# A change to a kernel

A Trainium2 kernel in raw Bass. Each change is traced through the code before it is run; then its result is given, and at the end why.

## The inputs

From the reference program:

~~~python
D_MODEL = 1024
BATCH = 1
SEQ = 1024
DEPTH = 1
MLA_HEADS = 8
MLA_NOPE = 64
MLA_ROPE = 32
MLA_V = 64
MLA_Q_RANK = 256
MLA_KV_RANK = 128
ROPE_THETA = 10000.0
DIFF_HEADS = 4
DIFF_HEAD_DIM = 64
DIFF_V = 2 * DIFF_HEAD_DIM
T5_BUCKETS = 32
T5_MAX_DIST = 128
N_EXPERTS = 32
TOP_K = 4
D_EXPERT = 1024
SWIGLU_LIMIT = 7.0
SWIGLU_ALPHA = 1.702
Q_BLOCK = 128
EXPERT_BLOCK = 128
NORM_EPS = 1e-5
NEG_INF = -1e30
OFF_KV = MLA_Q_RANK
OFF_DQ = OFF_KV + MLA_KV_RANK + MLA_ROPE
OFF_DK = OFF_DQ + DIFF_HEADS * 2 * DIFF_HEAD_DIM
OFF_DV = OFF_DK + DIFF_HEADS * 2 * DIFF_HEAD_DIM
OFF_GATE = OFF_DV + DIFF_HEADS * DIFF_V
IN_TOTAL = OFF_GATE + 2 * D_MODEL
IN_SPLITS = (OFF_KV, OFF_DQ, OFF_DK, OFF_DV, OFF_GATE)
kernel_name = "hybrid_mla_diffattn_t5_moe"
_drawn_inputs = setup_inputs
def setup_inputs(seed: int = 0) -> dict:
    key = jax.random.key(seed)
    ks = jax.random.split(key, 24)
    f32 = jnp.float32
    def nrm(k, shape, scale):
        return jax.random.normal(k, shape, f32) * scale
    mla_q_out = MLA_HEADS * (MLA_NOPE + MLA_ROPE)
    mla_kv_out = MLA_HEADS * (MLA_NOPE + MLA_V)
    x = jax.random.normal(ks[0], (BATCH, SEQ, D_MODEL), f32)
    offset = jax.random.randint(ks[1], (BATCH, 1), 0, 4096, dtype=jnp.int32)
    positions = (offset + jnp.arange(SEQ, dtype=jnp.int32)[None, :]).astype(jnp.int32)
    return {
        "x": x,
        "positions": positions,
        "norm_mix": 1.0 + nrm(ks[2], (DEPTH, D_MODEL), 0.02),
        "w_in": nrm(ks[3], (DEPTH, D_MODEL, IN_TOTAL), D_MODEL ** -0.5),
        "mla_q_norm": 1.0 + nrm(ks[4], (DEPTH, MLA_Q_RANK), 0.02),
        "w_q_b": nrm(ks[5], (DEPTH, MLA_Q_RANK, mla_q_out), MLA_Q_RANK ** -0.5),
        "mla_kv_norm": 1.0 + nrm(ks[6], (DEPTH, MLA_KV_RANK), 0.02),
        "w_kv_b": nrm(ks[7], (DEPTH, MLA_KV_RANK, mla_kv_out), MLA_KV_RANK ** -0.5),
        "diff_lambda": nrm(ks[8], (DEPTH, 4, DIFF_HEAD_DIM), 0.1),
        "diff_subln": 1.0 + nrm(ks[9], (DEPTH, DIFF_V), 0.02),
        "rel_bias": nrm(ks[10], (T5_BUCKETS, DIFF_HEADS), 0.5),
        "w_up_mla": nrm(ks[11], (DEPTH, MLA_HEADS * MLA_V, D_MODEL), (MLA_HEADS * MLA_V) ** -0.5),
        "w_up_diff": nrm(ks[12], (DEPTH, DIFF_HEADS * DIFF_V, D_MODEL), (DIFF_HEADS * DIFF_V) ** -0.5),
        "w_out": nrm(ks[13], (DEPTH, D_MODEL, D_MODEL), D_MODEL ** -0.5),
        "norm_ffn": 1.0 + nrm(ks[14], (DEPTH, D_MODEL), 0.02),
        "w_router": nrm(ks[15], (DEPTH, D_MODEL, N_EXPERTS), D_MODEL ** -0.5),
        "b_router": nrm(ks[16], (DEPTH, N_EXPERTS), 0.01),
        "w1": nrm(ks[17], (DEPTH, N_EXPERTS, D_MODEL, 2 * D_EXPERT), D_MODEL ** -0.5),
        "b1": nrm(ks[18], (DEPTH, N_EXPERTS, 2 * D_EXPERT), 0.02),
        "w2": nrm(ks[19], (DEPTH, N_EXPERTS, D_EXPERT, D_MODEL), D_EXPERT ** -0.5),
        "b2": nrm(ks[20], (DEPTH, N_EXPERTS, D_MODEL), 0.02),
        "norm_final": 1.0 + nrm(ks[21], (D_MODEL,), 0.02),
    }
def setup_inputs(seed=0):
    import zlib
    import numpy as np
    out = dict(_drawn_inputs(seed))
    spreads = {}
    factors = {'mla_q_norm': 4.626,
     'mla_kv_norm': 4.683,
     'b1': 16.43,
     'b2': 18.856,
     'norm_final': 20.755,
     'diff_subln': 16.491,
     'b_router': 3.928,
     'norm_ffn': 4.101}
    for name, (base, spread) in spreads.items():
        noise = np.random.default_rng([zlib.crc32(name.encode()), seed]).standard_normal(out[name].shape)
        drawn = base * np.exp(spread * noise) if base else spread * noise
        out[name] = __import__('jax').numpy.asarray(drawn.astype(out[name].dtype))
    for name, factor in factors.items():
        out[name] = (out[name] * factor).astype(out[name].dtype)
    return out
~~~

## The kernel

This version passes the check below. Parts that the changes do not touch are left out, as marked.

~~~python
from contextlib import ExitStack
import numpy as np
import concourse.bass as bass
from concourse import mybir
F32 = mybir.dt.float32
I32 = mybir.dt.int32
U32 = mybir.dt.uint32
ALU = mybir.AluOpType
ACT = mybir.ActivationFunctionType
AX = mybir.AxisListType.X
P = 128
SEQ = 1024
D = 1024
KT = D // P
TT = SEQ // P
HALF = 512
EPS = 1e-5
NEG = -1e30
MLA_HEADS, NOPE, ROPE, MLA_V = 8, 64, 32, 64
Q_RANK, KV_RANK = 256, 128
HEAD_QK = NOPE + ROPE
DIFF_HEADS, DIFF_DIM, DIFF_V = 4, 64, 128
# ... lines 23 to 25 left out
DIFF_SCALE = float(DIFF_DIM) ** -0.5
OFF_KV = Q_RANK
OFF_KR = OFF_KV + KV_RANK
OFF_DQ = OFF_KR + ROPE
OFF_DK = OFF_DQ + DIFF_HEADS * 2 * DIFF_DIM
# ... lines 31 to 54 left out
QK = R + 20480
PROB, PROB_T, ROT = R, R + 4096, R + 6144
QA, CKV, COS, SIN, KR, W_ST = 40960, 43008, 44032, 45056, 46080, 47104
# ... lines 58 to 64 left out
PICKED, MEMBER, EARLIER, PLACE, EXPERT_ROW, ENTRY, FILL, TRI, B_IN, ZERO = (
    43008, 44032, 44288, 44576, 44832, 45280, 45344, 45856, 46880, 49952)
ORDER = 10240
# ... lines 68 to 76 left out
    half = np.arange(0, ROPE, 2, dtype=np.float32) / np.float32(ROPE)
# ... lines 78 to 85 left out
        self.x, self.positions, self.norm_mix, self.w_in = a["x"], a["positions"], a["norm_mix"], a["w_in"]
# ... lines 87 to 93 left out
        self.pair_bias = a["pair_bias"]
class Since:
    def __init__(self, sem, count):
        self.sem, self.count = sem, count
class Chain:
    def __init__(self, eng, sem, base=0):
        self.eng, self.sem, self.n = eng, sem, base
# ... lines 101 to 104 left out
def segments(g, scope, which):
    sizes = [b - a for a, b in zip(SEGMENTS, SEGMENTS[1:] + (ARENA,))]
    for n in which:
        g.arena[n] = scope.enter_context(g.nc.sbuf_tensor(f"arena{n}_{g.generation}", [P, sizes[n]], F32))
    g.generation += 1
def parts(g, scope, n):
    g.parts = [scope.enter_context(g.nc.sbuf_tensor(f"parts{s}_{g.generation}", [P, 8 * SEQ], mybir.dt.float32r)) for s in range(n)]
    g.generation += 1
def setup(nc, ctx):
# ... lines 114 to 116 left out
    g.sem = lambda name: ctx.enter_context(nc.semaphore(name))
    g.banks = ctx.enter_context(nc.psum_tensor("banks", [P, 8 * HALF], F32))
    g.ident = g.sb("ident", [P, P])
    g.ones = g.sb("ones", [P, P])
    g.flip = g.sb("flip", [P, P])
    g.before = g.sb("before", [P, P])
# ... lines 123 to 130 left out
    g.lam = g.sb("lam", [P, 8])
    g.den = g.sb("den", [P, 64])
    g.ssq = g.sb("ssq", [P, 32])
    g.best, g.best_at = g.sb("best", [P, 8 * TT]), g.sb("best_at", [P, 8 * TT], U32)
    g.total = g.sb("total", [P, 1], I32)
    g.job_expert, g.job_place, g.job_count = (g.sb(n, [P, JOBS + 2], I32) for n in ("job_expert", "job_place", "job_count"))
    g.entries, g.rows = g.sb("entries", [P, (JOBS + 2) * 2 * JH]), g.sb("rows", [P, 2 * JH], I32)
    g.w_in = [g.sem(f"w_in{s}") for s in range(RING_SLOTS)]
# ... lines 139 to 143 left out
    g.general_dma, g.general_steps = g.sem("general_dma"), g.sem("general_steps")
# ... lines 145 to 149 left out
def at(g, off, n):
    for tensor, start in zip(g.arena, SEGMENTS):
        if start <= off and off + n <= start + tensor.shape[1]:
            return tensor[:, off - start:off - start + n]
    raise ValueError("a region lies across segments of the arena")
def tiled(g, off, a, n):
    return at(g, off, a * n).rearrange("p (a n) -> p a n", a=a)
def bank(g, b, n=1):
    return g.banks[:, b * HALF:(b + n) * HALF]
# ... lines 159 to 165 left out
    ht = tiled(g, HT, KT, SEQ)
    xs, hs = tiled(g, X_IN, 4, D), tiled(g, H_N, 2, D)
    total, root, inv = g.stat[:, 0:8], g.stat[:, 8:16], g.stat[:, 16:24]
# ... lines 169 to 230 left out
def stage_latents(g, io):
# ... lines 232 to 234 left out
    projected, lat_out, lat_sq, lat_sum, lat_root, lat_done = (
        g.sem(n) for n in ("projected", "lat_out", "lat_sq", "lat_sum", "lat_root", "lat_done"))
    row_made, row_out, row_moved, row_flipped, bias_made, bias_masked = (
        g.sem(n) for n in ("row_made", "row_out", "row_moved", "row_flipped", "bias_made", "bias_masked"))
    g.row_made, g.row_out = row_made, row_out
    value_made, value_out, angles, trig, steps = (
        g.sem(n) for n in ("value_made", "value_out", "angles", "trig", "latent_steps"))
    w_v = io.w_in.rearrange("(k p) n -> p k n", p=P)
    ht = tiled(g, HT, KT, SEQ)
    wst = at(g, W_ST, 4 * SEQ).rearrange("p (s k c) -> p s k c", s=4, k=KT)
# ... lines 245 to 249 left out
    rows = g.rope
# ... lines 251 to 257 left out
    bias_t = tiled(g, BIAS_T, DIFF_HEADS, 256)
    kr, rot = at(g, KR, SEQ)[NOPE:HEAD_QK], at(g, SQ, SEQ)[NOPE:HEAD_QK]
    toeplitz = nc.dram_tensor("bias_by_distance", (DIFF_HEADS, 384), F32).ap()
# ... lines 261 to 412 left out
    def end(i):
        return TT - 1 if general else i
    def late_before(u):
        return sum(end(w % TT) >= 4 for w in range(u))
# ... lines 417 to 428 left out
MLA_MASKS_IN = GENERAL_IN + TT * GENERAL_OUT
DIFF_BIASES_IN = MLA_MASKS_IN + 16 * TT * MLA_HEADS
# ... lines 431 to 451 left out
def make_pair_biases(g, dve):
    nc, v = g.nc, general_views(g)
    dve.wait_ge(g.general_dma, GENERAL_IN)
    first = Chain(dve, g.general_steps)
# ... lines 456 to 472 left out
def load_pair(g, io, sp, hp):
# ... lines 474 to 476 left out
    half = ROPE // 2
    for k in range(2):
        for to, step, col, n in ((0, NOPE, 0, NOPE), (2 * NOPE, ROPE, NOPE, ROPE),
                                 (2 * NOPE + 2 * ROPE, ROPE, NOPE + half, half),
                                 (2 * NOPE + 2 * ROPE + half, ROPE, NOPE, half)):
            dst = wq[:, k, (to // step) * step:(to // step + 2) * step].rearrange("p (j c) -> p j c", j=2)
            sp.dma_start(dst[:, :, to % step:to % step + n],
                         wq_v[:, k, bass.ds(2 * hp, 2), col:col + n]).then_inc(g.w_pair, 16)
    sp.dma_start(wk.rearrange("p (j c) -> p j c", j=2),
                 wk_v[:, bass.ds(2 * hp, 2), 0:NOPE]).then_inc(g.w_pair, 16)
def stage_mla(g, io):
    nc = g.nc
    w_pair = g.w_pair
    projected, qk_copied, q_rotated, rot_steps = (
        g.sem(n) for n in ("pair_projected", "qk_copied", "q_rotated", "rot_steps"))
# ... lines 492 to 497 stand in the diff
    wq = tiled(g, W_PAIR, 2, 256)
    wk = at(g, W_PAIR + 512, P)
    q_t = [at(g, QK + (2 * j) * SEQ, SEQ) for j in range(2)]
    k_t = [at(g, QK + (2 * j + 1) * SEQ, SEQ) for j in range(2)]
    prob, prob_t, rot = tiled(g, PROB, 2, SEQ), tiled(g, PROB_T, 2, SEQ), tiled(g, ROT, 2, SEQ)
    v, y = tiled(g, V_MLA, TT, HALF), tiled(g, Y_MLA, TT, HALF)
    neg_max, total, inv = g.den[:, 0:16], g.den[:, 16:32], g.den[:, 32:48]
    with nc.Block() as block:
        @block.sync
        def _(sp):
# ... lines 508 to 513 stand in the diff
                if not general:
                    pool.nop()
                    return
                move_pair_biases(g, io, pool)
                with pool.Fori(0, MLA_HEADS // 2) as hp:
                    for u in range(UNITS):
                        pool.wait_ge(scored, UNITS * hp + (u + 1))
                        pool.sem_inc(g.carried, 1)
                        pool.dma_start(mask[:, u % 2, :], io.pair_bias[0, (u % TT) * P:(u % TT + 1) * P, :]).then_inc(g.general_dma, 16)
                        pool.wait_ge(g.general_dma, MLA_MASKS_IN + 16 * (UNITS * hp + (u + 1)))
# ... lines 524 to 526 left out
        def _(pe):
            def attend(general):
                end, late_before = key_range(general)
                with pe.Fori(0, MLA_HEADS // 2) as hp:
                    base = UNITS * hp
# ... lines 532 to 543 left out
                    def score(u):
                        j, i = divmod(u, TT)
                        if u >= 2:
                            pe.wait_ge(exped, base + u - 1)
                        keys = (end(i) + 1) * P
                        for c in range(0, keys, HALF):
                            n = min(HALF, keys - c)
                            last = nc.tensor.matmul(bank(g, 2 * (u % 2) + c // HALF)[:, 0:n], q_t[j][0:HEAD_QK, i * P:(i + 1) * P],
                                                    k_t[j][0:HEAD_QK, c:c + n], start=True, stop=True)
                        last.then_inc(scored, 1)
                    def turn(u):
# ... lines 555 to 565 left out
                    def apply(u):
                        j, i = divmod(u, TT)
                        pe.wait_ge(pt_act, base + u + 1)
                        if end(i) >= 4:
                            pe.wait_ge(pt_dve, late_before(UNITS) * hp + (late_before(u) + 1))
                        pe.wait_ge(y_out, base + u + 1)
                        for kt in range(end(i) + 1):
                            last = nc.tensor.matmul(bank(g, 6 + u % 2)[:, 0:MLA_V], prob_t[:, u % 2, kt * P:(kt + 1) * P],
                                                    v[:, kt, bass.ds((2 * hp + j) * MLA_V, MLA_V)], start=(kt == 0), stop=(kt == end(i)))
                        last.then_inc(applied, 1)
# ... lines 576 to 587 left out
        def _(dve):
            nc.vector.tensor_copy(k_t[0][NOPE:HEAD_QK, :], at(g, KR, SEQ)[NOPE:HEAD_QK]).then_inc(q_rotated, 1)
            nc.vector.tensor_copy(k_t[1][NOPE:HEAD_QK, :], at(g, KR, SEQ)[NOPE:HEAD_QK]).then_inc(y_out, 2)
            def attend(general):
# ... lines 592 to 594 left out
                with dve.Fori(0, MLA_HEADS // 2) as hp:
# ... lines 596 to 614 left out
                    def copy_late(u):
                        j, i = divmod(u, TT)
                        if end(i) < 4:
                            return
                        dve.wait_ge(turned1, late_before(UNITS) * hp + (late_before(u) + 1))
                        nc.vector.tensor_copy(prob_t[:, u % 2, HALF:(end(i) + 1) * P], bank(g, 5)[:, 0:(end(i) - 3) * P]).then_inc(pt_dve, 1)
                    def store_y(u):
                        j, i = divmod(u, TT)
                        dve.wait_ge(applied, base + u + 1)
                        nc.vector.reciprocal(inv[:, u:u + 1], total[:, u:u + 1]).then_inc(inverted, 1)
                        dve.wait_ge(inverted, base + u + 1)
                        nc.vector.tensor_scalar(y[:, i, bass.ds((2 * hp + j) * MLA_V, MLA_V)], bank(g, 6 + u % 2)[:, 0:MLA_V],
                                                inv[:, u:u + 1], None, ALU.mult).then_inc(y_out, 1)
# ... lines 628 to 638 left out
        def _(act):
            def attend(general):
                end, late_before = key_range(general)
                with act.Fori(0, MLA_HEADS // 2) as hp:
                    base = UNITS * hp
# ... lines 644 to 646 left out
                    act.wait_ge(projected, 3 * hp + 3)
                    for j in range(2):
                        nc.scalar.activation(k_t[j][0:NOPE, :], bank(g, 4, 2)[j * NOPE:(j + 1) * NOPE], ACT.Copy,
                                             scale=MLA_SCALE).then_inc(qk_copied, 1)
                    def exp(u):
                        keys = (end(u % TT) + 1) * P
                        act.wait_ge(max_known, base + u + 1)
                        nc.scalar.activation(prob[:, u % 2, 0:keys], bank(g, 2 * (u % 2), 2)[:, 0:keys], ACT.Exp,
                                             bias=neg_max[:, u:u + 1], accum_out=total[:, u:u + 1]).then_inc(exped, 1)
                    def copy_early(u):
                        keys = min(HALF, (end(u % TT) + 1) * P)
                        act.wait_ge(turned0, base + u + 1)
                        nc.scalar.activation(prob_t[:, u % 2, 0:keys], bank(g, 4)[:, 0:keys], ACT.Copy).then_inc(pt_act, 1)
                    exp(0)
                    for u in range(UNITS):
                        if u + 1 < UNITS:
# ... lines 663 to 672 stand in the diff
    summed = g.sem("diff_summed")
# ... lines 674 to 696 stand in the diff
                if not general:
                    pool.nop()
                    return
                with pool.Fori(0, DIFF_HEADS) as h:
                    for i in range(TT):
                        pool.wait_ge(scored, HALVES * h + (2 * i + 1))
                        pool.sem_inc(g.carried, 1)
                        pool.dma_start(pair_bias[:, i % 2, :].unsqueeze(1), io.pair_bias.rearrange("h (i p) k -> p h i k", p=P)[:, bass.ds(h + 1, 1), i, :]).then_inc(g.general_dma, 16)
                        pool.wait_ge(g.general_dma, DIFF_BIASES_IN + 16 * (TT * h + (i + 1)))
                        pool.sem_inc(g.carried, 1)
            either(g, pool, bring_biases)
        @block.tensor
# ... lines 709 to 767 stand in the diff
            dve.wait_ge(lam_steps, 1)
            nc.vector.tensor_tensor(g.lam[:, 4:5], g.lam[:, 3:4], g.lam[:, 2:3], ALU.subtract).then_inc(lam_steps, 1)
            dve.wait_ge(lam_steps, 2)
            nc.vector.tensor_scalar(g.lam[:, 5:6], g.lam[:, 4:5], -LAMBDA_INIT, None, ALU.add).then_inc(lam_steps, 1)
            dve.wait_ge(lam_steps, 3)
# ... lines 773 to 862 stand in the diff
    return io.w_out.rearrange("(k p) n -> p k n", p=P)
def stage_merge(g, io):
    nc = g.nc
    sub_steps = g.sem("sub_steps")
    GAIN, ROOTED, INVERTED, NORMED, ALL_NORMED = 1, 2, 3, 4, 5
# ... lines 868 to 871 left out
    ht, yt = tiled(g, HT, KT, SEQ), tiled(g, Y_T, KT, SEQ)
    y_m, y_d = tiled(g, Y_MLA, TT, HALF), tiled(g, Y_DIFF, TT, HALF)
    h_hi, h_lo = (part[:, :].rearrange("p (k t) -> p k t", k=KT) for part in g.parts[0:2])
    w_parts = g.parts[2][:, :].rearrange("p (s c b k n) -> p s c b k n", s=2, c=2, b=2, k=KT)
# ... lines 876 to 878 left out
    w_in = io.w_in.rearrange("(k p) n -> p k n", p=P)
    w_um, w_ud = (a.rearrange("(k p) n -> p k n", p=P) for a in (io.w_up_mla, io.w_up_diff))
    with nc.Block() as block:
# ... lines 882 to 895 left out
        def _(pe):
            for n in range(16):
                a, h = divmod(n, 2)
                src = y_m if a < 4 else y_d
# ... lines 900 to 942 left out
            def high(s, rounds):
                act.wait_ge(w_tile[s], 64 * rounds + 64)
                nc.scalar.activation(w_parts[:, s, 0], at(g, W_MERGE + 3072 * s, 2 * SEQ).rearrange("p (b k n) -> p b k n", b=2, k=KT),
                                     ACT.Copy).then_inc(w_hi_ready, 1)
# ... lines 947 to 981 left out
            def low(f, s):
                dve.wait_ge(w_hi_ready, f + 1)
                nc.vector.tensor_tensor(w_parts[:, s, 1], at(g, W_MERGE + 3072 * s, 2 * SEQ).rearrange("p (b k n) -> p b k n", b=2, k=KT),
                                        w_parts[:, s, 0], ALU.subtract).then_inc(w_lo_ready, 1)
# ... lines 986 to 1025 left out
    made, added, squared, rooted, normed, turned, h2t_ready, scored, biased, chosen = (
        g.sem("out_" + n) for n in ("made", "added", "squared", "rooted", "normed", "turned", "h2t_ready", "scored", "biased", "chosen"))
# ... lines 1028 to 1040 left out
    entry, fill, zero = at(g, ENTRY, 2 * TK), at(g, FILL, 512), at(g, ZERO, D)
    total, root, inv = g.stat[:, 0:8], g.stat[:, 8:16], g.stat[:, 16:24]
# ... lines 1043 to 1088 left out
            def project(t):
                if t >= 2:
                    pe.wait_ge(added, t - 1)
                for c, ks, h in ((0, range(OUT_FIRST), 0), (0, range(OUT_FIRST), 1), (1, range(OUT_FIRST, KT), 0), (1, range(OUT_FIRST, KT), 1)):
                    if t == 0 and h == 0:
                        pe.wait_ge(w_out_in[c], 16)
                    for k in ks:
                        last = nc.tensor.matmul(bank(g, 2 * (t % 2) + h), merged[:, k, t * P:(t + 1) * P], w_out[:, k, h * HALF:(h + 1) * HALF],
                                                start=(k == 0), stop=(k == KT - 1))
                last.then_inc(made, 1)
            def turn(t):
                pe.wait_ge(normed, t + 1)
                if t >= 1:
                    pe.wait_ge(h2t_ready, t)
                for k in range(KT):
                    last = nc.tensor.transpose(bank(g, 4, 2)[:, k * P:(k + 1) * P], h2[:, t % 2, k * P:(k + 1) * P], g.ident[:, :])
                last.then_inc(turned, 1)
# ... lines 1106 to 1135 left out
            def exp(t):
                act.wait_ge(shifted, t + 1)
                tile = wts[:, t * TOP_K:(t + 1) * TOP_K]
                nc.scalar.activation(tile, tile, ACT.Exp).then_inc(exps, 1)
# ... lines 1140 to 1237 left out
    before, perm = at(g, ORDER + 256, JOBS)[0:JOBS], at(g, ORDER + 320, JOBS)[0:JOBS]
    turn, key_of = at(g, ORDER + 384, 1)[0:JOBS], at(g, ORDER + 400, 1)[0:JOBS]
# ... lines 1240 to 1367 left out
        src = io.w1.rearrange("e (k p) n -> p e k n", p=P)
# ... lines 1369 to 1372 left out
        src = io.w2.rearrange("e (k p) n -> p e k n", p=P)
        col = (slot - 4) * HALF
        eng.dma_start(w2[slot - 4].unsqueeze(1), src[:, bass.ds(expert, 1), :, col:col + HALF]).then_inc(g.w_in[slot], 16)
FEW = 16
# ... lines 1377 to 1381 left out
        rows = P if h < halves else FEW
# ... lines 1383 to 1388 left out
        self.total, self.root, self.inv = g.stat[:, 0:8], g.stat[:, 8:16], g.stat[:, 16:24]
# ... lines 1390 to 1392 left out
def stage_experts(g, io):
# ... lines 1394 to 1420 left out
    end = Closing(g)
    with nc.Block() as block:
# ... lines 1423 to 1596 left out
            def high(n, q, wide):
                if q % 4 == 0:
                    act.wait_ge(g.w_in[4 + q // 4], 16 * n + 16)
                if wide and q < 4:
                    first_free(act, n, W1_PIECES + q - 4)
                if wide and q >= 4:
                    second_free(act, n, q - 4)
                if not wide and q >= 6:
                    act.wait_ge(piece_used, 2 * n + (q - 5))
                nc.scalar.activation(second_part(q, wide)[:, 0], piece_of(q), ACT.Copy).then_inc(w_hi_ready, 1)
# ... lines 1607 to 1676 left out
        def _(dve):
# ... lines 1678 to 1691 left out
            def low(n, q, wide):
                dve.wait_ge(w_hi_ready, 8 * n + (q + 1))
                part = second_part(q, wide)
                nc.vector.tensor_tensor(part[:, 1], piece_of(q), part[:, 0], ALU.subtract).then_inc(w_lo_ready, 1)
# ... lines 1696 to 1754 left out
            total = dve.value_load(g.total[0:1, 0:1], min_val=EXPERTS, max_val=JOBS)
            with dve.Fori(0, JOBS) as n:
                with dve.If(total > n):
                    expert = dve.value_load(g.job_expert[0:1, bass.ds(n, 1)], min_val=0, max_val=EXPERTS - 1)
                    count = dve.value_load(g.job_count[0:1, bass.ds(n, 1)], min_val=0, max_val=SEQ)
                    next_count = dve.value_load(g.job_count[0:1, bass.ds(n + 1, 1)], min_val=0, max_val=SEQ)
# ... lines 1761 to 1767 left out
            for t in range(TT):
                dve.wait_ge(end.rooted, t + 2)
                nc.vector.reciprocal(end.inv[:, t:t + 1], end.root[:, t:t + 1]).then_inc(end.inverted, 1)
                dve.wait_ge(end.inverted, TT + t + 1)
                nc.vector.scalar_tensor_tensor(out=end.y[:, t, :], in0=end.x[:, t, :], scalar=end.inv[:, t:t + 1], in1=end.gain,
                                               op0=ALU.mult, op1=ALU.mult).then_inc(end.normed, 1)
def program(nc, io):
    ctx = ExitStack()
# ... lines 1776 to 1784 stand in the diff
        segments(g, ctx, (3,))
        with ExitStack() as scope:
            segments(g, scope, (1, 5))
            stage_out(g, io)
            stage_route(g, io)
        with ExitStack() as scope:
            parts(g, scope, 2)
            stage_experts(g, io)
_INS = ['x', 'positions', 'norm_mix', 'w_in', 'mla_q_norm', 'w_q_b', 'mla_kv_norm', 'w_kv_b', 'diff_lambda', 'diff_subln',
        'rel_bias', 'w_up_mla', 'w_up_diff', 'w_out', 'norm_ffn', 'w_router', 'b_router', 'w1', 'b1', 'w2', 'b2', 'norm_final']
def kernel(**inputs):
# ... lines 1796 to 1802 left out
    for name, a in given.items():
# ... lines 1804 to 1809 left out
        dram[name] = nc.dram_tensor(f"in_{name}", a.shape, _mybir.dt.from_np(a.dtype), kind="ExternalInput").ap()
    dram['out'] = nc.dram_tensor("out_0", (1, SEQ, D), _mybir.dt.float32, kind="ExternalOutput").ap()
    dram['acc'] = nc.dram_tensor("acc_rows", (ROWS, D), F32).ap()
    dram['h2'] = nc.dram_tensor("h2_rows", (ROWS, D), F32).ap()
    dram['pair_bias'] = nc.dram_tensor("pair_bias", (1 + DIFF_HEADS, SEQ, SEQ), F32).ap()
    dram['lists'] = nc.dram_tensor("lists", (EXPERTS * LIST, 2), F32).ap()
# ... lines 1816 to 1818 left out
~~~

## The check

Each version is built for the chip and then run in the instruction-level simulator with its race detector on. The run must end, and the outputs must be finite and agree with the reference within bounds. A version can fail by a data race, a semaphore race, a deadlock, NaN or inf, wrong values, a read of memory that it has not written, or a refusal by the build. The simulator fills memory that was never written with NaN and refuses most reads of bytes that still belong to an earlier tile. The race detector takes semaphore waits and drains, with what follows from them, as order. Queue order serves between TensorE's matmuls and transposes, except in the row-tile case below; on another engine it does not order a compute instruction's write after an earlier compute instruction's read, whatever the distance. It also counts as data races, when nothing orders them, two engines on one PSUM bank and 32-partition quadrant, reads included; two matmuls from different row tiles of one tiling mode into one bank and quadrant; and two Pool instructions in which different Q7 cores both read or both write the same 16 partitions, the cores being counted from each operand's start partition. A wait on an engine's compute instruction covers its earlier compute instructions. Most reads of SBUF or PSUM bytes last written under another tensor's name are refused, padding included.

## Change 1, to the kernel above

~~~diff
--- before.py
+++ after.py
@@ -492,6 +492,7 @@
     scored, masked, max_known, exped, turned0, turned1, pt_act, pt_dve, applied, inverted, y_out = (
         g.sem("mla_" + n) for n in ("scored", "masked", "max_known", "exped", "turned0", "turned1", "pt_act", "pt_dve",
                                     "applied", "inverted", "y_out"))
+    g.w_head = [g.sem(f"diff_w_head{n}") for n in range(3)]
     UNITS = 2 * TT
     mask = tiled(g, MASK_TILE, 2, SEQ)
     qa, ckv = tiled(g, QA, 2, SEQ), at(g, CKV, SEQ)
@@ -508,6 +509,8 @@
             with sp.Fori(1, MLA_HEADS // 2) as hp:
                 sp.wait_ge(projected, 3 * hp)
                 load_pair(g, io, sp, hp)
+            sp.wait_ge(q_rotated, MLA_HEADS + 1)
+            load_head(g, io, sp, 0)
         @block.gpsimd
         def _(pool):
             def bring_masks(general):
@@ -663,10 +666,35 @@
                             exp(u + 1)
                         copy_early(u)
             either(g, act, attend)
+DIFF_STEPS = TT * DIFF_HEADS
+KEY, QUERY = 0, 1
+def unit_of(n, general):
+    kinds = ((KEY, 0), (KEY, 1), (QUERY, 0), (QUERY, 1)) if general else ((KEY, 0), (QUERY, 0), (KEY, 1), (QUERY, 1))
+    return (n // 4,) + kinds[n % 4]
+def units_before(u, general):
+    return 4 * (u // TT) + (4 if u % TT >= 4 else 3 if general else 2)
+def unit_plan(general):
+    ahead = 4 if general else 2
+    fill = [[] for u in range(DIFF_STEPS)]
+    if general:
+        for u in range(24):
+            fill[u] = [(4 + u // 2, 4 * (u % 2) + k) for k in range(4)]
+    else:
+        for u, ks in enumerate((range(0, 8), range(8, 12), range(12, 16))):
+            fill[u] = [(2 + k // KT, k % KT) for k in ks]
+        for u in range(3, 27):
+            fill[u] = [(4 + (u - 3) // 2, 4 * ((u - 3) % 2) + k) for k in range(4)]
+    done = [[n for n, k in fill[u] if k == KT - 1] for u in range(DIFF_STEPS)]
+    return ahead, fill, done
+def head_weights(g, h):
+    return tiled(g, (ROT, QK, QK + 2 * SEQ, ROT)[h], 2 * KT, P).rearrange("p (s k) c -> p s k c", s=2)
+def load_head(g, io, sp, h):
+    w_v = io.w_in.rearrange("(k p) n -> p k n", p=P)
+    for s, off in ((KEY, OFF_DK), (QUERY, OFF_DQ)):
+        sp.dma_start(head_weights(g, h)[:, s], w_v[:, :, off + P * h:off + P * (h + 1)]).then_inc(g.w_head[h % 3], 16)
 def stage_diff(g, io):
     nc = g.nc
-    w_q, w_k, projected, q_copied, k_copied, lam_steps = (
-        g.sem("diff_" + n) for n in ("w_q", "w_k", "projected", "q_copied", "k_copied", "lam_steps"))
+    projected, hi_made, lo_made, lam_steps = (g.sem("diff_" + n) for n in ("projected", "hi_made", "lo_made", "lam_steps"))
     scored, biased, max_known, exped, weighed, combined, turned0, turned1, pt_act, pt_dve, applied, y_out = (
         g.sem("diff_" + n) for n in ("scored", "biased", "max_known", "exped", "weighed", "combined", "turned0", "turned1",
                                      "pt_act", "pt_dve", "applied", "y_out"))
@@ -674,23 +702,21 @@
     HALVES = 2 * TT
     pair_bias = tiled(g, MASK_TILE, 2, SEQ)
     ht = tiled(g, HT, KT, SEQ)
-    wst = at(g, W_ST, 2 * SEQ).rearrange("p (s k c) -> p s k c", s=2, k=KT)
-    q_t, k_t = at(g, QK, SEQ), at(g, QK + SEQ, SEQ)
+    part = [g.parts[0][:, n * SEQ:(n + 1) * SEQ] for n in range(8)]
+    q_c, k_c, k_low = part[0:2], [part[2:4], part[4:6]], part[6:8]
+    first, second = slice(0, DIFF_DIM), slice(DIFF_DIM, P)
     prob, prob_t = tiled(g, PROB, 4, SEQ), tiled(g, PROB_T, 2, SEQ)
     v, y = tiled(g, V_DIFF, TT, HALF), tiled(g, Y_DIFF, TT, HALF)
     bias_t = tiled(g, BIAS_T, DIFF_HEADS, 256)
     neg_max, total, inv, share = g.den[:, 0:16], g.den[:, 16:32], g.den[:, 32:48], g.den[:, 48:56]
-    w_v = io.w_in.rearrange("(k p) n -> p k n", p=P)
+    unit_bank = lambda n, general: bank(g, 6 if n % 2 and n < unit_plan(general)[0] else 7)
     with nc.Block() as block:
         @block.sync
         def _(sp):
-            def load_head(h):
-                sp.dma_start(wst[:, 0], w_v[:, :, bass.ds(OFF_DQ + P * h, P)]).then_inc(w_q, 16)
-                sp.dma_start(wst[:, 1], w_v[:, :, bass.ds(OFF_DK + P * h, P)]).then_inc(w_k, 16)
-            load_head(0)
-            with sp.Fori(1, DIFF_HEADS) as h:
-                sp.wait_ge(projected, 2 * h)
-                load_head(h)
+            for h in (1, 2):
+                load_head(g, io, sp, h)
+            sp.wait_ge(projected, 4)
+            load_head(g, io, sp, 3)
         @block.gpsimd
         def _(pool):
             def bring_biases(general):
@@ -709,59 +735,76 @@
         def _(pe):
             def attend(general):
                 end, late_before = key_range(general)
-                with pe.Fori(0, DIFF_HEADS) as h:
-                    base, ub = HALVES * h, TT * h
-                    for s, w in ((0, w_q), (1, w_k)):
-                        pe.wait_ge(w, 16 * h + 16)
-                        for c in range(2):
-                            for k in range(KT):
-                                last = nc.tensor.matmul(bank(g, 2 * s + c), wst[:, s, k, :], ht[:, k, c * HALF:(c + 1) * HALF],
-                                                        start=(k == 0), stop=(k == KT - 1))
+                ahead, fill, done = unit_plan(general)
+                def project(n, k):
+                    h, kind, c = unit_of(n, general)
+                    if k == 0:
+                        pe.wait_ge(g.w_head[h % 3], 64 if h == 3 else 32)
+                        if n >= ahead:
+                            pe.wait_ge(lo_made, n)
+                        elif n >= 2:
+                            pe.wait_ge(lo_made, n - 1)
+                    last = nc.tensor.matmul(unit_bank(n, general), head_weights(g, h)[:, kind, k, :], ht[:, k, c * HALF:(c + 1) * HALF],
+                                            start=(k == 0), stop=(k == KT - 1))
+                    if k == KT - 1:
                         last.then_inc(projected, 1)
-                    pe.wait_ge(q_copied, h + 1)
-                    pe.wait_ge(k_copied, h + 1)
-                    def score(i):
-                        keys = (end(i) + 1) * P
-                        for c in range(2):
-                            s = 2 * i + c
-                            if s >= 2:
-                                pe.wait_ge(exped, base + s - 1)
-                            rows = slice(c * DIFF_DIM, (c + 1) * DIFF_DIM)
-                            for a in range(0, keys, HALF):
-                                n = min(HALF, keys - a)
-                                last = nc.tensor.matmul(bank(g, 2 * c + a // HALF)[:, 0:n], q_t[rows, i * P:(i + 1) * P],
-                                                        k_t[rows, a:a + n], start=True, stop=True)
-                            last.then_inc(scored, 1)
-                    def turn(i):
-                        pe.wait_ge(combined, ub + i + 1)
-                        for grp in range(1 + end(i) // 4):
-                            if grp == 0 and i >= 1:
-                                pe.wait_ge(pt_act, ub + i)
-                            if grp == 1 and late_before(i):
-                                pe.wait_ge(pt_dve, late_before(TT) * h + late_before(i))
-                            for kt in range(4 * grp, min(4 * grp + 4, end(i) + 1)):
-                                last = nc.tensor.transpose(bank(g, 4 + grp)[:, (kt % 4) * P:(kt % 4 + 1) * P],
-                                                           prob[:, 2 * (i % 2), kt * P:(kt + 1) * P], g.ident[:, :])
-                            last.then_inc((turned0, turned1)[grp], 1)
-                    def apply(i):
-                        pe.wait_ge(pt_act, ub + i + 1)
-                        if end(i) >= 4:
-                            pe.wait_ge(pt_dve, late_before(TT) * h + (late_before(i) + 1))
-                        pe.wait_ge(y_out, ub + i + 1)
-                        for kt in range(end(i) + 1):
-                            last = nc.tensor.matmul(bank(g, 6 + i % 2)[:, 0:DIFF_V], prob_t[:, i % 2, kt * P:(kt + 1) * P],
-                                                    v[:, kt, bass.ds(h * DIFF_V, DIFF_V)], start=(kt == 0), stop=(kt == end(i)))
-                        last.then_inc(applied, 1)
-                    score(0)
-                    for i in range(TT):
-                        if i + 1 < TT:
-                            score(i + 1)
-                        if i == TT - 1:
-                            apply(i - 1)
-                        turn(i)
-                        if 1 <= i < TT - 1:
-                            apply(i - 1)
-                    apply(TT - 1)
+                def score(u, c):
+                    h, i = divmod(u, TT)
+                    keys, s = (end(i) + 1) * P, 2 * u + c
+                    if c == 0:
+                        pe.wait_ge(lo_made, units_before(u, general))
+                    if s >= 2:
+                        pe.wait_ge(exped, s - 1)
+                    rows, cols = (first, second)[c], slice(i * P, (i + 1) * P)
+                    for a in range(0, keys, HALF):
+                        n = min(HALF, keys - a)
+                        out = bank(g, 2 * c + a // HALF)[:, 0:n]
+                        nc.tensor.matmul(out, q_c[c][:, cols], k_c[h % 2][c][:, a:a + n], start=True, stop=False)
+                        last = nc.tensor.matmul(out, q_c[c][rows, cols], k_low[h % 2][rows, a:a + n], start=False, stop=True)
+                    last.then_inc(scored, 1)
+                def turn(u):
+                    i = u % TT
+                    pe.wait_ge(combined, u + 1)
+                    for grp in range(1 + end(i) // 4):
+                        if grp == 0 and u >= 1:
+                            pe.wait_ge(pt_act, u)
+                        if grp == 1 and late_before(u):
+                            pe.wait_ge(pt_dve, late_before(u))
+                        for kt in range(4 * grp, min(4 * grp + 4, end(i) + 1)):
+                            last = nc.tensor.transpose(bank(g, 4 + grp)[:, (kt % 4) * P:(kt % 4 + 1) * P],
+                                                       prob[:, 2 * (u % 2), kt * P:(kt + 1) * P], g.ident[:, :])
+                        last.then_inc((turned0, turned1)[grp], 1)
+                def apply(u):
+                    h, i = divmod(u, TT)
+                    pe.wait_ge(pt_act, u + 1)
+                    if end(i) >= 4:
+                        pe.wait_ge(pt_dve, late_before(u) + 1)
+                    pe.wait_ge(y_out, u + 2)
+                    for kt in range(end(i) + 1):
+                        last = nc.tensor.matmul(bank(g, 6)[:, 0:DIFF_V], prob_t[:, u % 2, kt * P:(kt + 1) * P],
+                                                v[:, kt, h * DIFF_V:(h + 1) * DIFF_V], start=(kt == 0), stop=(kt == end(i)))
+                    last.then_inc(applied, 1)
+                for n in range(ahead):
+                    for k in range(KT):
+                        project(n, k)
+                score(0, 0)
+                score(0, 1)
+                for u in range(DIFF_STEPS):
+                    half = len(fill[u]) // 2
+                    if u + 1 < DIFF_STEPS:
+                        score(u + 1, 0)
+                    for n, k in fill[u][:half]:
+                        project(n, k)
+                    if u + 1 < DIFF_STEPS:
+                        score(u + 1, 1)
+                    for n, k in fill[u][half:]:
+                        project(n, k)
+                    if u == DIFF_STEPS - 1:
+                        apply(u - 1)
+                    turn(u)
+                    if 1 <= u < DIFF_STEPS - 1:
+                        apply(u - 1)
+                apply(DIFF_STEPS - 1)
             either(g, pe, attend)
         @block.vector
         def _(dve):
@@ -773,90 +816,123 @@
             nc.vector.tensor_copy(g.lam[:, 6:7], g.lam[:, 5:6]).then_inc(y_out, 2)
             def attend(general):
                 end, late_before = key_range(general)
-                with dve.Fori(0, DIFF_HEADS) as h:
-                    base, ub = HALVES * h, TT * h
-                    dve.wait_ge(projected, 2 * h + 2)
-                    nc.vector.tensor_copy(k_t, bank(g, 2, 2)).then_inc(k_copied, 1)
-                    def row_max(i):
-                        keys, near = (end(i) + 1) * P, 0 if general else max(0, i - 1) * P
-                        for c in range(2):
-                            s = 2 * i + c
-                            dve.wait_ge(scored, base + s + 1)
-                            sc = bank(g, 2 * c, 2)
-                            if general:
-                                dve.wait_ge(g.general_dma, DIFF_BIASES_IN + 16 * (ub + i + 1))
-                                nc.vector.tensor_tensor(sc, sc, pair_bias[:, i % 2, :], ALU.add).then_inc(biased, 1)
-                            else:
-                                nc.vector.tensor_tensor(sc[:, near:keys], sc[:, near:keys],
-                                                        bias_t[:, bass.ds(h, 1), 2 * P - (keys - near):2 * P], ALU.add).then_inc(biased, 1)
-                            dve.wait_ge(biased, base + s + 1)
-                            nc.vector.reduce_max(neg_max[:, s:s + 1], sc[:, 0:keys], AX, negate=True).then_inc(max_known, 1)
-                    def combine(i):
-                        dve.wait_ge(exped, base + 2 * i + 2)
-                        nc.vector.reciprocal(inv[:, 2 * i:2 * i + 2], total[:, 2 * i:2 * i + 2]).then_inc(weighed, 1)
-                        dve.wait_ge(weighed, 2 * (ub + i) + 1)
-                        nc.vector.scalar_tensor_tensor(out=share[:, i:i + 1], in0=total[:, 2 * i:2 * i + 1], scalar=g.lam[:, 5:6],
-                                                       in1=inv[:, 2 * i + 1:2 * i + 2], op0=ALU.mult, op1=ALU.mult).then_inc(weighed, 1)
-                        dve.wait_ge(weighed, 2 * (ub + i) + 2)
-                        keys, s = (end(i) + 1) * P, 2 * (i % 2)
-                        nc.vector.scalar_tensor_tensor(out=prob[:, s, 0:keys], in0=prob[:, s + 1, 0:keys], scalar=share[:, i:i + 1],
-                                                       in1=prob[:, s, 0:keys], op0=ALU.mult, op1=ALU.add).then_inc(combined, 1)
-                    def copy_late(i):
-                        if end(i) < 4:
-                            return
-                        dve.wait_ge(turned1, late_before(TT) * h + (late_before(i) + 1))
-                        nc.vector.tensor_copy(prob_t[:, i % 2, HALF:(end(i) + 1) * P], bank(g, 5)[:, 0:(end(i) - 3) * P]).then_inc(pt_dve, 1)
-                    def store_y(i):
-                        dve.wait_ge(applied, ub + i + 1)
-                        nc.vector.tensor_scalar(y[:, i, bass.ds(h * DIFF_V, DIFF_V)], bank(g, 6 + i % 2)[:, 0:DIFF_V],
-                                                inv[:, 2 * i:2 * i + 1], None, ALU.mult).then_inc(y_out, 1)
-                    row_max(0)
-                    combine(0)
-                    for i in range(TT):
-                        if i + 1 < TT:
-                            row_max(i + 1)
-                        copy_late(i)
-                        if i + 1 < TT:
-                            combine(i + 1)
-                        if i >= 1:
-                            store_y(i - 1)
-                    store_y(TT - 1)
+                ahead, fill, done = unit_plan(general)
+                def low(n):
+                    h, kind, c = unit_of(n, general)
+                    cols, src = slice(c * HALF, (c + 1) * HALF), unit_bank(n, general)
+                    dve.wait_ge(hi_made, n + 1)
+                    if kind == KEY:
+                        k0, k1 = k_c[h % 2]
+                        nc.vector.tensor_tensor(k_low[h % 2][first, cols], src[first], k0[first, cols], ALU.subtract)
+                        nc.vector.tensor_tensor(k_low[h % 2][second, cols], src[second], k1[second, cols], ALU.subtract).then_inc(lo_made, 1)
+                    else:
+                        nc.vector.scalar_tensor_tensor(out=q_c[0][second, cols], in0=src[first], scalar=DIFF_SCALE, in1=q_c[0][first, cols],
+                                                       op0=ALU.mult, op1=ALU.subtract)
+                        nc.vector.scalar_tensor_tensor(out=q_c[1][first, cols], in0=src[second], scalar=DIFF_SCALE, in1=q_c[1][second, cols],
+                                                       op0=ALU.mult, op1=ALU.subtract).then_inc(lo_made, 1)
+                def row_max(u):
+                    h, i = divmod(u, TT)
+                    keys, near = (end(i) + 1) * P, 0 if general else max(0, i - 1) * P
+                    for c in range(2):
+                        s = 2 * u + c
+                        dve.wait_ge(scored, s + 1)
+                        sc = bank(g, 2 * c, 2)
+                        if general:
+                            dve.wait_ge(g.general_dma, DIFF_BIASES_IN + 16 * (u + 1))
+                            nc.vector.tensor_tensor(sc, sc, pair_bias[:, i % 2, :], ALU.add).then_inc(biased, 1)
+                        else:
+                            nc.vector.tensor_tensor(sc[:, near:keys], sc[:, near:keys],
+                                                    bias_t[:, h, 2 * P - (keys - near):2 * P], ALU.add).then_inc(biased, 1)
+                        dve.wait_ge(biased, s + 1)
+                        nc.vector.reduce_max(neg_max[:, s % HALVES:s % HALVES + 1], sc[:, 0:keys], AX, negate=True).then_inc(max_known, 1)
+                def combine(u):
+                    i = u % TT
+                    dve.wait_ge(exped, 2 * u + 2)
+                    nc.vector.reciprocal(inv[:, 2 * i:2 * i + 2], total[:, 2 * i:2 * i + 2]).then_inc(weighed, 1)
+                    dve.wait_ge(weighed, 2 * u + 1)
+                    nc.vector.scalar_tensor_tensor(out=share[:, i:i + 1], in0=total[:, 2 * i:2 * i + 1], scalar=g.lam[:, 5:6],
+                                                   in1=inv[:, 2 * i + 1:2 * i + 2], op0=ALU.mult, op1=ALU.mult).then_inc(weighed, 1)
+                    dve.wait_ge(weighed, 2 * u + 2)
+                    keys, s = (end(i) + 1) * P, 2 * (u % 2)
+                    nc.vector.scalar_tensor_tensor(out=prob[:, s, 0:keys], in0=prob[:, s + 1, 0:keys], scalar=share[:, i:i + 1],
+                                                   in1=prob[:, s, 0:keys], op0=ALU.mult, op1=ALU.add).then_inc(combined, 1)
+                def copy_late(u):
+                    i = u % TT
+                    if end(i) < 4:
+                        return
+                    dve.wait_ge(turned1, late_before(u) + 1)
+                    nc.vector.tensor_copy(prob_t[:, u % 2, HALF:(end(i) + 1) * P], bank(g, 5)[:, 0:(end(i) - 3) * P]).then_inc(pt_dve, 1)
+                def store_y(u):
+                    h, i = divmod(u, TT)
+                    dve.wait_ge(applied, u + 1)
+                    nc.vector.tensor_scalar(y[:, i, h * DIFF_V:(h + 1) * DIFF_V], bank(g, 6)[:, 0:DIFF_V],
+                                            inv[:, 2 * i:2 * i + 1], None, ALU.mult).then_inc(y_out, 1)
+                for n in range(ahead):
+                    low(n)
+                row_max(0)
+                combine(0)
+                for u in range(DIFF_STEPS):
+                    if u + 1 < DIFF_STEPS:
+                        row_max(u + 1)
+                    copy_late(u)
+                    if u + 1 < DIFF_STEPS:
+                        combine(u + 1)
+                    for n in done[u]:
+                        low(n)
+                    if u >= 1:
+                        store_y(u - 1)
+                store_y(DIFF_STEPS - 1)
             either(g, dve, attend)
-            dve.wait_ge(y_out, TT * DIFF_HEADS + 2)
+            dve.wait_ge(y_out, DIFF_STEPS + 2)
         @block.scalar
         def _(act):
             nc.scalar.activation(g.lam[:, 2:4], g.lam[:, 0:2], ACT.Exp).then_inc(lam_steps, 1)
             def attend(general):
                 end, late_before = key_range(general)
-                with act.Fori(0, DIFF_HEADS) as h:
-                    base, ub = HALVES * h, TT * h
-                    act.wait_ge(projected, 2 * h + 1)
-                    nc.scalar.activation(q_t, bank(g, 0, 2), ACT.Copy, scale=DIFF_SCALE).then_inc(q_copied, 1)
-                    def exp(i):
-                        keys = (end(i) + 1) * P
-                        for c in range(2):
-                            s = 2 * i + c
-                            act.wait_ge(max_known, base + s + 1)
-                            nc.scalar.activation(prob[:, s % 4, 0:keys], bank(g, 2 * c, 2)[:, 0:keys], ACT.Exp,
-                                                 bias=neg_max[:, s:s + 1], accum_out=total[:, s:s + 1]).then_inc(exped, 1)
-                    def square(i):
-                        act.wait_ge(y_out, ub + i + 3)
-                        nc.scalar.activation(at(g, QA, P), y[:, i, bass.ds(h * DIFF_V, DIFF_V)], ACT.Square,
-                                             accum_out=g.ssq[:, bass.ds(h + 4 * i, 1)]).then_inc(summed, 1)
-                        act.wait_ge(summed, ub + i + 1)
-                    def copy_early(i):
-                        keys = min(HALF, (end(i) + 1) * P)
-                        act.wait_ge(turned0, ub + i + 1)
-                        nc.scalar.activation(prob_t[:, i % 2, 0:keys], bank(g, 4)[:, 0:keys], ACT.Copy).then_inc(pt_act, 1)
-                    exp(0)
-                    for i in range(TT):
-                        if i + 1 < TT:
-                            exp(i + 1)
-                        copy_early(i)
-                        if i >= 2:
-                            square(i - 2)
-                    square(TT - 2)
-                    square(TT - 1)
+                ahead, fill, done = unit_plan(general)
+                def high(n):
+                    h, kind, c = unit_of(n, general)
+                    cols, src = slice(c * HALF, (c + 1) * HALF), unit_bank(n, general)
+                    act.wait_ge(projected, n + 1)
+                    if kind == KEY:
+                        k0, k1 = k_c[h % 2]
+                        for out, rows in ((k0[first, cols], first), (k0[second, cols], first), (k1[second, cols], second), (k1[first, cols], second)):
+                            last = nc.scalar.activation(out, src[rows], ACT.Copy)
+                    else:
+                        for c0, rows in ((0, first), (1, second)):
+                            last = nc.scalar.activation(q_c[c0][rows, cols], src[rows], ACT.Copy, scale=DIFF_SCALE)
+                    last.then_inc(hi_made, 1)
+                def exp(u):
+                    keys = (end(u % TT) + 1) * P
+                    for c in range(2):
+                        s = 2 * u + c
+                        act.wait_ge(max_known, s + 1)
+                        nc.scalar.activation(prob[:, s % 4, 0:keys], bank(g, 2 * c, 2)[:, 0:keys], ACT.Exp,
+                                             bias=neg_max[:, s % HALVES:s % HALVES + 1],
+                                             accum_out=total[:, s % HALVES:s % HALVES + 1]).then_inc(exped, 1)
+                def square(u):
+                    h, i = divmod(u, TT)
+                    act.wait_ge(y_out, u + 3)
+                    nc.scalar.activation(at(g, QA, P), y[:, i, h * DIFF_V:(h + 1) * DIFF_V], ACT.Square,
+                                         accum_out=g.ssq[:, h + 4 * i:h + 4 * i + 1]).then_inc(summed, 1)
+                    act.wait_ge(summed, u + 1)
+                def copy_early(u):
+                    keys = min(HALF, (end(u % TT) + 1) * P)
+                    act.wait_ge(turned0, u + 1)
+                    nc.scalar.activation(prob_t[:, u % 2, 0:keys], bank(g, 4)[:, 0:keys], ACT.Copy).then_inc(pt_act, 1)
+                for n in range(ahead):
+                    high(n)
+                exp(0)
+                for u in range(DIFF_STEPS):
+                    if u + 1 < DIFF_STEPS:
+                        exp(u + 1)
+                    copy_early(u)
+                    for n in done[u]:
+                        high(n)
+                    if u >= 2:
+                        square(u - 2)
+                square(DIFF_STEPS - 2)
+                square(DIFF_STEPS - 1)
             either(g, act, attend)
 OUT_FIRST = 3
 def out_weights(io):
@@ -1776,9 +1852,14 @@
     with ctx, nc.allow_non_contiguous_dma(reason="columns of gains and biases: a few KiB"):
         g = setup(nc, ctx)
         with ExitStack() as scope:
-            segments(g, scope, (3, 1, 5))
-            for stage in (stage_norm, stage_latents, stage_mla, stage_diff):
-                stage(g, io)
+            segments(g, scope, (3, 1))
+            with ExitStack() as early:
+                segments(g, early, (5,))
+                for stage in (stage_norm, stage_latents, stage_mla):
+                    stage(g, io)
+            with ExitStack() as late:
+                parts(g, late, 1)
+                stage_diff(g, io)
         with ExitStack() as scope:
             parts(g, scope, 3)
             stage_merge(g, io)
~~~

### Trace

1. The diff, hunk by hunk.
 - `stage_mla`: three semaphores `g.w_head`. SP gains `sp.wait_ge(q_rotated, MLA_HEADS + 1)` and `load_head(g, io, sp, 0)`, a DMA into ROT.
 - New helpers: `unit_of`, `units_before`, `unit_plan`, `head_weights` (ROT, QK, QK+2048, ROT), `load_head`.
 - `stage_diff` set-up: `hi_made`, `lo_made`; float32r parts `q_c`, `k_c`, `k_low`; units in banks 6 and 7; SP loads heads 1, 2, 3.
 - PE: head loop unrolled into 32 steps, projections interleaved, score made of two matmuls, `apply` always in bank 6.
 - DVE: `low(n)`, global counters. ACT: `high(n)`, global counters.
 - `program`: segment 5 closed after MLA; one parts tensor opened for diff.

2. Head 0's load. Does the DMA overwrite ROT while MLA uses it? The printed increments of `q_rotated` start with 1 from the first `tensor_copy`. One per rotated head would give 1 + 8 = 9 = `MLA_HEADS + 1`; the rotation lines are left out. A count of 9 would then come from the DVE instruction that ends the last rotation, after its reads of `rot`. ROT is R+6144 to R+8192; `prob_t` ends at R+6144, so the remaining attention work does not touch it. PE waits for 32 on `w_head[0]` in the next stage.

3. Semaphore sharing. `w_head[h % 3]`: heads 0 and 3 share one. Head 3 is issued after `sp.wait_ge(projected, 4)`. `projected` 4 follows PE's wait for 32, and unit_of gives head 0 to n = 0..3 in both orders, so its weights have been read. Head 3 waits for 64, the full total. Heads 1 and 2 land in QK to QK+4096, which held MLA's `q_t` and `k_t` in the block that has ended. No partial count is used.

4. The plan, non-general, ahead = 2. Units 0 (K0) and 1 (Q0) precede; fill[0] = unit 2, fill[1..2] = unit 3, then two steps per unit from u = 3. Score needs: step 3 issues score(4), needing `lo_made` 4; unit 3 ends in step 2. Step 7 issues score(8), needing 6; unit 5 ends at u = 6. Step 11 needs 8; unit 7 ends at 10. Step 23 needs 14; unit 13 ends at 22. Step 27 needs 16; unit 15 ends at 26. General: step 7 needs 7; unit 6 ends at 5; the last unit 15 fills u = 22, 23. Counts match.

5. Can the interleaving deadlock? In step u, `project(n, 0)` waits `lo_made >= n`. DVE runs low(n-1) in step u-1 after `row_max(u)`, `copy_late(u-1)` and `combine(u)`. Those need score(u) and turn(u-1), both earlier on PE. ACT's high(n-1) follows exp(u) and copy_early(u-1), likewise earlier. `score(u+1, 0)` needs exped 2u+1 and `score(u+1, 1)` needs 2u+2, both from exp(u) in ACT's step u-1. `apply(u-1)` needs y_out u+1: two initial plus store_y(0..u-2), the last in DVE's step u-1. At u = 31, apply(30) needs 32, met by store_y(29) in step 30; apply(31) needs 33, met by store_y(30). No cycle.

6. PSUM. Unit 0 uses bank 7, unit 1 bank 6, later units bank 7. In general mode unit 2 (bank 7) waits lo_made 1, unit 3 (bank 6) waits 2. ACT reads in high; DVE waits `hi_made`; PE waits `lo_made`, so the three take turns. Does apply's bank 6 meet unit 1 or 3? apply(0) follows score(0) and turn(1), after the units in bank 6 were evacuated (`lo_made` 2; in general mode project(4) waits 4). apply(u) waits y_out u+2, that is store_y(u-1), so one bank suffices. Banks 4 and 5 keep `pt_act` u and `pt_dve` late_before(u), now global.

7. Row tiles. Each score writes a 128-row matmul, then a 64-row one into the same bank. c = 0 uses rows 0..63 in banks 0, 1; c = 1 uses rows 64..127 in banks 2, 3. Two different 64-row tiles therefore never share a bank, and the 128-row matmul is another tiling mode. The group is start then stop, with nothing else in that bank between; the Trainium skill's PSUM page says the start clears the bank's bits and the next matmul accumulates.

8. Arithmetic. `q_c[0]` = [q1 high; q1 low], `k_c[..][0]` = [k1 high; k1 high]; their product is q1·k1high. The second matmul adds q1high·k1low. For c = 1 the halves are swapped: `q_c[1][first]` is low, `[second]` high, and `k_low[second]` matches. The scale is on q in both high and low. Only low·low is dropped.

9. Operands. The DVE instructions in `low` have one PSUM and one SBUF input, within the PSUM page's limit of one PSUM input; the different-quadrant hang on the Vector page needs two SBUF inputs. ACT copies from partitions 0..63 to 64..127; MLA's key copies likewise shift partitions.

10. Overwrites. Head 1's Q0 (unit 5) rewrites q columns 0..511 after `projected` 6, later on PE than scores 0..3. Q1 (unit 7) follows score(7). In general mode unit 7 ends at u = 7 and score(7) was issued in step 6. k parts alternate by h%2: head 2's K0 begins at u = 11 (8 in general), after head 0's score(7). `neg_max` and `total` wrap modulo 16, and scored, exped and max_known order the reuse. `inv[:, 2i]`, read by store_y(u), is rewritten by combine(u+8); y_out to PE's apply, then scored, max_known and exped, order it. prob slots: exp(u+2) follows score(u+2), issued after turn(u).

11. First reads of new bytes. For u < 4 keys reach at most 512, and K0, Q0 wrote those columns; u >= 4 waits for all four units. In general mode score(0) waits for K0, K1, Q0. All are written under the parts tensor's own name.

12. Memory. Is anything diff reads in segment 5? SEGMENTS, BIAS_T and MASK_TILE are in lines left out. CKV to the end of W_ST is 43008 to 51200, 8192 floats, just the parts size; QA at 40960 lies below. That fits a segment 5 of dead latents, but cannot be proved from the printed lines. No space total can be formed.

13. Forecast: no fault is met in the printed lines. The riskiest new access is the DMA into ROT during MLA, ordered by `sp.wait_ge(q_rotated, MLA_HEADS + 1)`; next is segment 5's closing, whose bounds are not printed. A pass is expected.

Verdict before the run: it passes the check (chance of passing: 77 in 100).

### Result

The version passed the check. It also gave the right result on a Trainium2 chip.

## Why change 1 passed

A near version deadlocked:

~~~text
DeadlockException: Deadlock detected!
simulate(): machine quiescent with 49 timeline(s) still parked — deadlock:
  core 0 I-4132: parked on SemWait { wait: SyncWait { sync_type: semaphore, id: 172, ant_name: Some("diff_projected"), wait_mode: sem_ge_imm, wait_value: Some(4), wait_reg: None }, receive_overhead_ns: 0 }
  core 0 I-5571: parked on SemWait { wait: SyncWait { sync_type: semaphore, id: 174, ant_name: Some("diff_lo_made"), wait_mode: sem_ge_imm, wait_value: Some(3), wait_reg: None }, receive_overhead_ns: 29 }
[cut]
~~~

From that version to this one:

~~~diff
--- before.py
+++ after.py
@@ -681,5 +681,5 @@
             fill[u] = [(4 + u // 2, 4 * (u % 2) + k) for k in range(4)]
     else:
-        for u, ks in enumerate((range(0, 6), range(6, 12), range(12, 16))):
+        for u, ks in enumerate((range(0, 8), range(8, 12), range(12, 16))):
             fill[u] = [(2 + k // KT, k % KT) for k in ks]
         for u in range(3, 27):
~~~

The place most likely to break was the fill plan against `pe.wait_ge(lo_made, n)`: a unit may start only after DVE has evacuated the previous one. The line that keeps it right is `enumerate((range(0, 8), range(8, 12), range(12, 16)))`. Unit 2 lies wholly in step 0, so `done[0] = [2]`. DVE runs `low(2)` in step 0, behind `row_max(1)`, and PE starts unit 3 in step 1.

In the near version fill[1] held unit 2's k = 6, 7 and unit 3's k = 0 to 3. The first half of that list is three items, ending in `project(3, 0)`, which PE reaches between `score(2, 0)` and `score(2, 1)` and where it waits for `lo_made` 3. That increment is `low(2)`, now in DVE's step 1 behind `row_max(2)`, which needs `scored` 6 from `score(2, 1)`. ACT's `high(2)` likewise sits behind `exp(2)`. This is the message's wait on `diff_lo_made` for 3. SP's wait on `diff_projected` for 4 follows, since unit 3 never finishes. The message prints no engine names, so the pairing comes from the code.

The deciding rule comes from the code: the increment waited for must not stand, on its own engine, behind a wait for something PE issues later.

The trace in hindsight. Step 5 decided it, with step 4's plan: it places `low(n-1)` a step earlier and checks that what it needs stands earlier on PE, which is what the near version breaks.

One false detail in step 5: "DVE runs low(n-1) in step u-1". At u = 0 there is no such step; unit 2 (unit 4 in the general plan) waits for 2 (4), met by the `low` calls before the loop. Likewise `exp(u)` at u = 0 stands before ACT's loop, not in its "step u-1".

Step 2's count of 9 rests on left-out lines. Step 9 leans on MLA's copies for the partition shift. Step 12 guesses segment 5's bounds. The result settles these doubts for this run. The near version differs only in the non-general plan, so its deadlock shows that this branch of `either` ran; nothing shown has the general plan run, so it counts as not run.

To carry over. When work is interleaved into another engine's steps by a table, check for each unit that the evacuation it waits for is not queued behind something the waiting engine issues only later, especially where one step's list finishes one unit and starts the next.
